# Conformer convolution stage: where the value half of the gated projection is evicted, and how depthwise taps are split between GpSimd and VectorE

A Trainium2 kernel in raw Bass, reviewed for correctness before it was run.

## The reference

~~~python
import math
import jax
import jax.numpy as jnp
from jax import lax
import numpy as np
import jax, jax.numpy as jnp
D_MODEL = 1024
BATCH = 1
SEQ = 512
DEPTH = 2
N_MIXERS = 2
N_POOL_LAYERS = (DEPTH + 1) // 2
N_ATTN_LAYERS = DEPTH // 2
POOL_WINDOWS = (2, 4, 8, 16)
N_POOL_GROUPS = len(POOL_WINDOWS)
POOL_GC = D_MODEL // N_POOL_GROUPS
HEAD_DIM = 64
N_HEADS = D_MODEL // HEAD_DIM
N_KV_HEADS = 4
N_GROUPS = N_HEADS // N_KV_HEADS
WINDOW = 128
BLOCK = 128
QKV_DIM = (N_HEADS + 2 * N_KV_HEADS) * HEAD_DIM
D_FF = 2816
CONV_W = 3
RMS_EPS = 1e-6
def rms_norm(x, g):
    xf = x.astype(jnp.float32)
    y = xf * lax.rsqrt(jnp.mean(xf * xf, axis=-1, keepdims=True) + RMS_EPS)
    return (y * g.astype(jnp.float32)).astype(x.dtype)
def alibi_slopes(n_heads):
    h = jnp.arange(1, n_heads + 1, dtype=jnp.float32)
    return jnp.exp2(-8.0 / n_heads * h)
def pool_mixer(h, w, b, scale):
    B, S, D = h.shape
    hf = h.astype(jnp.float32)
    csum = jnp.cumsum(hf, axis=1)
    t1 = jnp.arange(1, S + 1)
    outs = []
    for gi, win in enumerate(POOL_WINDOWS):
        sl = slice(gi * POOL_GC, (gi + 1) * POOL_GC)
        c = csum[..., sl]
        lo = jnp.pad(c, ((0, 0), (win, 0), (0, 0)))[:, :S]
        count = jnp.minimum(t1, win).astype(jnp.float32)
        mean = (c - lo) / count[None, :, None]
        outs.append(mean - hf[..., sl])
    p = jnp.stack(outs, axis=2).astype(h.dtype)
    y = jnp.einsum('bsgc,gcd->bsgd', p, w) + b
    return y.reshape(B, S, D) * scale
def swa_sink_attention(h, w_qkv, b_qkv, sinks, w_o):
    B, S, _ = h.shape
    nb = S // BLOCK
    qkv = h @ w_qkv + b_qkv
    q = qkv[..., :N_HEADS * HEAD_DIM].reshape(B, nb, BLOCK, N_KV_HEADS, N_GROUPS, HEAD_DIM)
    k = qkv[..., N_HEADS * HEAD_DIM:(N_HEADS + N_KV_HEADS) * HEAD_DIM].reshape(B, S, N_KV_HEADS, HEAD_DIM)
    v = qkv[..., (N_HEADS + N_KV_HEADS) * HEAD_DIM:].reshape(B, S, N_KV_HEADS, HEAD_DIM)
    def band(t):
        tp = jnp.pad(t, ((0, 0), (BLOCK, 0), (0, 0), (0, 0)))[:, :S]
        prev = tp.reshape(B, nb, BLOCK, N_KV_HEADS, HEAD_DIM)
        cur = t.reshape(B, nb, BLOCK, N_KV_HEADS, HEAD_DIM)
        return jnp.concatenate([prev, cur], axis=2)
    kb, vb = band(k), band(v)
    scores = jnp.einsum('bnqkgd,bnskd->bnkgqs', q, kb).astype(jnp.float32) * (HEAD_DIM ** -0.5)
    qi = jnp.arange(BLOCK)[:, None]
    kj = jnp.arange(2 * BLOCK)[None, :]
    dist = qi + BLOCK - kj
    key_pos = jnp.arange(nb)[:, None] * BLOCK - BLOCK + jnp.arange(2 * BLOCK)[None, :]
    mask = ((dist >= 0) & (dist < WINDOW))[None] & (key_pos >= 0)[:, None, :]
    slopes = alibi_slopes(N_HEADS).reshape(N_KV_HEADS, N_GROUPS)
    bias = -slopes[:, :, None, None] * dist.astype(jnp.float32)[None, None]
    scores = jnp.where(mask[None, :, None, None], scores + bias, -jnp.inf)
    sink = sinks.astype(jnp.float32).reshape(N_KV_HEADS, N_GROUPS)[None, None, :, :, None, None]
    m = jnp.maximum(jnp.max(scores, axis=-1, keepdims=True), sink)
    p = jnp.exp(scores - m)
    denom = jnp.sum(p, axis=-1, keepdims=True) + jnp.exp(sink - m)
    probs = (p / denom).astype(v.dtype)
    o = jnp.einsum('bnkgqs,bnskd->bnqkgd', probs, vb).reshape(B, S, N_HEADS * HEAD_DIM)
    return o @ w_o
def conv_glu_ffn(h, w_in, conv_w, conv_b, w_out):
    u = h @ w_in
    c = lax.conv_general_dilated(
        u, conv_w[:, None, :].astype(u.dtype), window_strides=(1,),
        padding=[(CONV_W - 1, 0)], dimension_numbers=('NWC', 'WIO', 'NWC'),
        feature_group_count=2 * D_FF) + conv_b
    a, g = c[..., :D_FF], c[..., D_FF:]
    return (a * jax.nn.silu(g)) @ w_out
def first_inputs(seed: int = 0) -> dict:
    key = jax.random.key(seed)
    ks = jax.random.split(key, 16)
    f32 = jnp.float32
    nrm = lambda k, shape, s: jax.random.normal(k, shape, f32) * s
    return {
        "x": nrm(ks[0], (BATCH, SEQ, D_MODEL), 1.0),
        "pool_w": nrm(ks[1], (N_POOL_LAYERS, N_POOL_GROUPS, POOL_GC, POOL_GC), POOL_GC ** -0.5),
        "pool_b": nrm(ks[2], (N_POOL_LAYERS, N_POOL_GROUPS, POOL_GC), 0.02),
        "pool_scale": 1.0 + nrm(ks[3], (N_POOL_LAYERS, D_MODEL), 0.05),
        "attn_w_qkv": nrm(ks[4], (N_ATTN_LAYERS, D_MODEL, QKV_DIM), D_MODEL ** -0.5),
        "attn_b_qkv": nrm(ks[5], (N_ATTN_LAYERS, QKV_DIM), 0.02),
        "attn_sinks": nrm(ks[6], (N_ATTN_LAYERS, N_HEADS), 0.5),
        "attn_w_o": nrm(ks[7], (N_ATTN_LAYERS, N_HEADS * HEAD_DIM, D_MODEL), (N_HEADS * HEAD_DIM) ** -0.5),
        "norm_mix": 1.0 + nrm(ks[8], (DEPTH, D_MODEL), 0.05),
        "norm_ffn": 1.0 + nrm(ks[9], (DEPTH, D_MODEL), 0.05),
        "ffn_w_in": nrm(ks[10], (DEPTH, D_MODEL, 2 * D_FF), D_MODEL ** -0.5),
        "ffn_conv_w": nrm(ks[11], (DEPTH, CONV_W, 2 * D_FF), CONV_W ** -0.5),
        "ffn_conv_b": nrm(ks[12], (DEPTH, 2 * D_FF), 0.02),
        "ffn_w_out": nrm(ks[13], (DEPTH, D_FF, D_MODEL), D_FF ** -0.5),
        "norm_f": 1.0 + nrm(ks[14], (D_MODEL,), 0.05),
    }
def first_block(x, pool_w, pool_b, pool_scale, attn_w_qkv, attn_b_qkv, attn_sinks, attn_w_o,
              norm_mix, norm_ffn, ffn_w_in, ffn_conv_w, ffn_conv_b, ffn_w_out, norm_f):
    h = x
    for i in range(DEPTH):
        hn = rms_norm(h, norm_mix[i])
        j = i // N_MIXERS
        if i % N_MIXERS == 0:
            mix = pool_mixer(hn, pool_w[j], pool_b[j], pool_scale[j])
        else:
            mix = swa_sink_attention(hn, attn_w_qkv[j], attn_b_qkv[j], attn_sinks[j], attn_w_o[j])
        h = h + mix
        hn = rms_norm(h, norm_ffn[i])
        h = h + conv_glu_ffn(hn, ffn_w_in[i], ffn_conv_w[i], ffn_conv_b[i], ffn_w_out[i])
    return rms_norm(h, norm_f)
DEPTH_2 = 1
N_MIXERS_2 = 4
D_FF_2 = 4 * D_MODEL
CONV_KERNEL = 31
SHORT_CONV = 3
FOX_HEADS = 16
FOX_HEAD_DIM = D_MODEL // FOX_HEADS
Q_BLOCK = 128
GLA_HEADS = 4
GLA_DK = D_MODEL // 2
GLA_DV = D_MODEL
GLA_DK_HEAD = GLA_DK // GLA_HEADS
GLA_DV_HEAD = GLA_DV // GLA_HEADS
GLA_GATE_RANK = 16
GLA_TAU = 16.0
GLA_CHUNK = 64
def _layers_of(m):
    return len(range(m, DEPTH_2, N_MIXERS_2))
def rms_norm_2(x, g):
    x32 = x.astype(jnp.float32)
    y = x32 * lax.rsqrt(jnp.mean(x32 * x32, axis=-1, keepdims=True) + RMS_EPS)
    return (y * g.astype(jnp.float32)).astype(x.dtype)
def layer_norm(x, g, b):
    x32 = x.astype(jnp.float32)
    mu = jnp.mean(x32, axis=-1, keepdims=True)
    xc = x32 - mu
    y = xc * lax.rsqrt(jnp.mean(xc * xc, axis=-1, keepdims=True) + RMS_EPS)
    return (y * g.astype(jnp.float32) + b.astype(jnp.float32)).astype(x.dtype)
def conformer_conv(x, w_in, b_in, conv_w, conv_b, ln_g, ln_b, w_out, b_out):
    a, g = jnp.split(x @ w_in + b_in, 2, axis=-1)
    h = a * jax.nn.sigmoid(g)
    h = lax.conv_general_dilated(
        h, conv_w[:, None, :].astype(h.dtype), window_strides=(1,),
        padding=[(CONV_KERNEL - 1, 0)],
        dimension_numbers=("NWC", "WIO", "NWC"),
        feature_group_count=D_MODEL) + conv_b
    h = jax.nn.silu(layer_norm(h, ln_g, ln_b))
    return h @ w_out + b_out
def short_gated_conv(x, w_in, conv_w, w_out):
    S = x.shape[1]
    gate_b, gate_c, h = jnp.split(x @ w_in, 3, axis=-1)
    u = gate_c * h
    up = jnp.pad(u, ((0, 0), (SHORT_CONV - 1, 0), (0, 0)))
    conv = conv_w[0] * up[:, 0:S]
    for k in range(1, SHORT_CONV):
        conv = conv + conv_w[k] * up[:, k:k + S]
    return (gate_b * conv) @ w_out
def forgetting_attention(x, w_qkv, q_g, k_g, w_f, b_f, w_out):
    Bsz, S, _ = x.shape
    q, k, v = jnp.split(x @ w_qkv, 3, axis=-1)
    heads = lambda t: t.reshape(Bsz, S, FOX_HEADS, FOX_HEAD_DIM).transpose(0, 2, 1, 3)
    q = rms_norm_2(heads(q), q_g)
    k = rms_norm_2(heads(k), k_g)
    v = heads(v)
    log_f = jax.nn.log_sigmoid((x @ w_f + b_f).astype(jnp.float32))
    c = jnp.cumsum(log_f, axis=1).transpose(0, 2, 1)
    n_blk = S // Q_BLOCK
    qb = q.reshape(Bsz, FOX_HEADS, n_blk, Q_BLOCK, FOX_HEAD_DIM).transpose(2, 0, 1, 3, 4)
    cb = c.reshape(Bsz, FOX_HEADS, n_blk, Q_BLOCK).transpose(2, 0, 1, 3)
    starts = jnp.arange(n_blk, dtype=jnp.int32) * Q_BLOCK
    key_pos = jnp.arange(S, dtype=jnp.int32)
    scale = FOX_HEAD_DIM ** -0.5
    def block(args):
        q_i, c_i, start = args
        s = jnp.einsum("bhqd,bhkd->bhqk", q_i, k).astype(jnp.float32) * scale
        s = s + c_i[..., :, None] - c[:, :, None, :]
        q_pos = start + jnp.arange(Q_BLOCK, dtype=jnp.int32)
        s = jnp.where(key_pos[None, :] <= q_pos[:, None], s, -jnp.inf)
        p = jax.nn.softmax(s, axis=-1)
        return jnp.einsum("bhqk,bhkd->bhqd", p.astype(v.dtype), v)
    o = lax.map(block, (qb, cb, starts))
    o = o.transpose(1, 0, 3, 2, 4).reshape(Bsz, S, D_MODEL)
    return o @ w_out
def gated_linear_attention(x, w_in, w_g1, w_g2, b_g, o_g, w_out):
    Bsz, S, _ = x.shape
    q, k, v, r = jnp.split(x @ w_in, [GLA_DK, 2 * GLA_DK, 2 * GLA_DK + GLA_DV], axis=-1)
    log_a = jax.nn.log_sigmoid(((x @ w_g1) @ w_g2 + b_g).astype(jnp.float32)) / GLA_TAU
    nc = S // GLA_CHUNK
    def chunks(t, dh):
        return t.astype(jnp.float32).reshape(Bsz, nc, GLA_CHUNK, GLA_HEADS, dh).transpose(1, 0, 3, 2, 4)
    qc = chunks(q, GLA_DK_HEAD) * (GLA_DK_HEAD ** -0.5)
    kc = chunks(k, GLA_DK_HEAD)
    vc = chunks(v, GLA_DV_HEAD)
    b = jnp.cumsum(chunks(log_a, GLA_DK_HEAD), axis=-2)
    b_last = b[..., -1:, :]
    q_t = qc * jnp.exp(b)
    k_t = kc * jnp.exp(-b)
    k_dec = kc * jnp.exp(b_last - b)
    causal = jnp.tril(jnp.ones((GLA_CHUNK, GLA_CHUNK), dtype=bool))
    att = jnp.where(causal, jnp.einsum("nbhtd,nbhsd->nbhts", q_t, k_t), 0.0)
    o_intra = jnp.einsum("nbhts,nbhse->nbhte", att, vc)
    def step(state, inp):
        q_i, kd_i, v_i, dl_i = inp
        o_i = jnp.einsum("bhtd,bhde->bhte", q_i, state)
        state = state * jnp.exp(dl_i)[..., None] + jnp.einsum("bhsd,bhse->bhde", kd_i, v_i)
        return state, o_i
    s0 = jnp.zeros((Bsz, GLA_HEADS, GLA_DK_HEAD, GLA_DV_HEAD), jnp.float32)
    _, o_inter = lax.scan(step, s0, (q_t, k_dec, vc, b_last[..., 0, :]))
    o = rms_norm_2(o_intra + o_inter, o_g)
    o = o.transpose(1, 0, 3, 2, 4).reshape(Bsz, S, GLA_DV).astype(x.dtype)
    return (o * jax.nn.silu(r)) @ w_out
def squared_relu_mlp(x, w1, w2):
    return jnp.square(jax.nn.relu(x @ w1)) @ w2
def second_inputs(seed: int = 0) -> dict:
    key = jax.random.key(seed)
    ks = iter(jax.random.split(key, 40))
    f32 = jnp.float32
    def nrm(shape, scale):
        return jax.random.normal(next(ks), shape, f32) * scale
    def gain(shape):
        return 1.0 + nrm(shape, 0.05)
    nA, nB, nC, nD = (_layers_of(m) for m in range(N_MIXERS_2))
    D = D_MODEL
    return {
        "x": nrm((BATCH, SEQ, D), 1.0),
        "mix_norm": gain((DEPTH_2, D)),
        "mlp_norm": gain((DEPTH_2, D)),
        "mlp_w1": nrm((DEPTH_2, D, D_FF_2), D ** -0.5),
        "mlp_w2": nrm((DEPTH_2, D_FF_2, D), D_FF_2 ** -0.5),
        "a_w_in": nrm((nA, D, 2 * D), D ** -0.5),
        "a_b_in": nrm((nA, 2 * D), 0.02),
        "a_conv_w": nrm((nA, CONV_KERNEL, D), CONV_KERNEL ** -0.5),
        "a_conv_b": nrm((nA, D), 0.02),
        "a_ln_g": gain((nA, D)),
        "a_ln_b": nrm((nA, D), 0.02),
        "a_w_out": nrm((nA, D, D), D ** -0.5),
        "a_b_out": nrm((nA, D), 0.02),
        "b_w_in": nrm((nB, D, 3 * D), D ** -0.5),
        "b_conv_w": nrm((nB, SHORT_CONV, D), SHORT_CONV ** -0.5),
        "b_w_out": nrm((nB, D, D), D ** -0.5),
        "c_w_qkv": nrm((nC, D, 3 * D), D ** -0.5),
        "c_q_norm": gain((nC, FOX_HEAD_DIM)),
        "c_k_norm": gain((nC, FOX_HEAD_DIM)),
        "c_w_f": nrm((nC, D, FOX_HEADS), 0.1 * D ** -0.5),
        "c_b_f": 2.0 + nrm((nC, FOX_HEADS), 1.0),
        "c_w_out": nrm((nC, D, D), D ** -0.5),
        "d_w_in": nrm((nD, D, 2 * GLA_DK + 2 * GLA_DV), D ** -0.5),
        "d_w_g1": nrm((nD, D, GLA_GATE_RANK), D ** -0.5),
        "d_w_g2": nrm((nD, GLA_GATE_RANK, GLA_DK), GLA_GATE_RANK ** -0.5),
        "d_b_g": nrm((nD, GLA_DK), 0.02),
        "d_o_norm": gain((nD, GLA_DV_HEAD)),
        "d_w_out": nrm((nD, GLA_DV, D), GLA_DV ** -0.5),
    }
def second_block(x, mix_norm, mlp_norm, mlp_w1, mlp_w2,
              a_w_in, a_b_in, a_conv_w, a_conv_b, a_ln_g, a_ln_b, a_w_out, a_b_out,
              b_w_in, b_conv_w, b_w_out,
              c_w_qkv, c_q_norm, c_k_norm, c_w_f, c_b_f, c_w_out,
              d_w_in, d_w_g1, d_w_g2, d_b_g, d_o_norm, d_w_out):
    for i in range(DEPTH_2):
        m, j = i % N_MIXERS_2, i // N_MIXERS_2
        h = rms_norm_2(x, mix_norm[i])
        if m == 0:
            y = conformer_conv(h, a_w_in[j], a_b_in[j], a_conv_w[j], a_conv_b[j],
                               a_ln_g[j], a_ln_b[j], a_w_out[j], a_b_out[j])
        elif m == 1:
            y = short_gated_conv(h, b_w_in[j], b_conv_w[j], b_w_out[j])
        elif m == 2:
            y = forgetting_attention(h, c_w_qkv[j], c_q_norm[j], c_k_norm[j],
                                     c_w_f[j], c_b_f[j], c_w_out[j])
        else:
            y = gated_linear_attention(h, d_w_in[j], d_w_g1[j], d_w_g2[j], d_b_g[j],
                                       d_o_norm[j], d_w_out[j])
        x = x + y
        x = x + squared_relu_mlp(rms_norm_2(x, mlp_norm[i]), mlp_w1[i], mlp_w2[i])
    return x
def setup_inputs(seed=0):
    out = dict(first_inputs(seed))
    for name, value in second_inputs(seed + 1).items():
        if name != "x":
            out[name + "_2"] = value
    return out
def reference(
    x, pool_w, pool_b, pool_scale, attn_w_qkv, attn_b_qkv, attn_sinks, attn_w_o, norm_mix,
    norm_ffn, ffn_w_in, ffn_conv_w, ffn_conv_b, ffn_w_out, norm_f, mix_norm_2, mlp_norm_2,
    mlp_w1_2, mlp_w2_2, a_w_in_2, a_b_in_2, a_conv_w_2, a_conv_b_2, a_ln_g_2, a_ln_b_2,
    a_w_out_2, a_b_out_2, b_w_in_2, b_conv_w_2, b_w_out_2, c_w_qkv_2, c_q_norm_2, c_k_norm_2,
    c_w_f_2, c_b_f_2, c_w_out_2, d_w_in_2, d_w_g1_2, d_w_g2_2, d_b_g_2, d_o_norm_2, d_w_out_2,
):
    x = first_block(
        x, pool_w, pool_b, pool_scale, attn_w_qkv, attn_b_qkv, attn_sinks, attn_w_o, norm_mix,
        norm_ffn, ffn_w_in, ffn_conv_w, ffn_conv_b, ffn_w_out, norm_f,
    )
    return second_block(
        x, mix_norm_2, mlp_norm_2, mlp_w1_2, mlp_w2_2, a_w_in_2, a_b_in_2, a_conv_w_2,
        a_conv_b_2, a_ln_g_2, a_ln_b_2, a_w_out_2, a_b_out_2, b_w_in_2, b_conv_w_2, b_w_out_2,
        c_w_qkv_2, c_q_norm_2, c_k_norm_2, c_w_f_2, c_b_f_2, c_w_out_2, d_w_in_2, d_w_g1_2,
        d_w_g2_2, d_b_g_2, d_o_norm_2, d_w_out_2,
    )
_drawn_inputs = setup_inputs
def setup_inputs(seed=0):
    import zlib
    import numpy as np
    out = dict(_drawn_inputs(seed))
    spreads = {}
    factors = {'attn_b_qkv': 3.691,
     'attn_sinks': 3.156,
     'ffn_conv_b': 3.04,
     'a_b_in_2': 4.511,
     'a_ln_b_2': 5.132,
     'a_b_out_2': 3.093}
    for name, (base, spread) in spreads.items():
        noise = np.random.default_rng([zlib.crc32(name.encode()), seed]).standard_normal(out[name].shape)
        drawn = base * np.exp(spread * noise) if base else spread * noise
        out[name] = jnp.asarray(drawn.astype(out[name].dtype))
    for name, factor in factors.items():
        out[name] = (out[name] * factor).astype(out[name].dtype)
    return out
~~~

## The kernel before

This version passed the check below.

Parts that the change does not touch are left out, as marked.

~~~python
from contextlib import ExitStack
import numpy as np
import concourse.bass as bass
from concourse import mybir
F32 = mybir.dt.float32
F32R = mybir.dt.float32r
ALU = mybir.AluOpType
ACT = mybir.ActivationFunctionType
AX_X = mybir.AxisListType.X
P = 128
D = 1024
T = 512
C = D // P
NBLK = T // P
EPS = 1e-6
WINDOWS = (2, 4, 8, 16)
PAD = max(WINDOWS)
HEADS, KV, HD = 16, 4, 64
REP = HEADS // KV
FF_PAIRS = 2816 // P
FF_PARTS = (8, 8, 6)
MLP_PARTS = (8, 8, 8, 8)
TAPS = 31
PE_TAPS = (8, 6, 6, 8, 8, 8, 14, 18)
SHIFTS = 2
GROUP = P // SHIFTS
GATE_AT = 8
DIAGS = 3
POOL_TAPS = (11, 11, 11, 10, 10, 10, 9, 5)
LATE_TAPS = (0, 6, 10, 13, 13, 13, 8, 0)
LATE_START = (2, 2, 2, 0, 0, 0, 0, 6)
PARTS = 6
SLOTS = 4
AHEAD = 3
KT = 8
MASKED = -1.0e30
OVERLAY = 17584
MIX_STEPS = 16
VEC_PARTS = [("pool_b", C), ("pool_scale", C), ("g_mix0", C), ("g_mix1", C), ("g_ffn0", C), ("g_ffn1", C),
             ("g_final", C), ("g_mix2", C), ("g_mlp2", C), ("b_qkv", 12), ("b_in", 2 * C), ("conv_b", C),
             ("ln_g", C), ("ln_b", C), ("b_out", C), ("sinks", HEADS), ("glu", 2 * FF_PAIRS * 8),
             ("conv_w", C * TAPS)]
VEC = {}
_at = 0
for _name, _n in VEC_PARTS:
    VEC[_name] = _at
    _at += _n
VEC_COLS = _at
CST_DIST, CST_INV, CST_ID = 0, 2 * P, 2 * P + PAD
CST_COLS = CST_ID + P
SLOPE = [float(np.float32(2.0 ** (-8.0 / HEADS * (h + 1)))) for h in range(HEADS)]
QKV_ORDER = (8, 10, 0, 1, 2, 3, 9, 11, 4, 5, 6, 7)
FIRST_UNITS = 6
STEPS = [(pr, n, ih) for pr in range(2) for n in range(NBLK) for ih in range(2)]
QKV_SLOT_TILES, WO_SLOT_TILES = 7, 8
WO_SLOT = 7
WO_HALVES = [(kh, th, c) for kh in range(2) for th in range(2) for c in range(C)]
SPLIT_SLOT = {0: (9,), 1: (10,), 2: (11,), 4: (12,), 5: (13,), 6: (14,), 7: (15,), 12: (16,), 13: (17,), 14: (18,), 15: (19,)}
QKV_EVICT_SLOT = {1: 6, 3: 8}
QKV_EVICT_EARLY = {3: 7, 5: 9, 6: 10, 7: 11}
QKV_OUT_SLOT = {2: 6, 3: 7, 4: 8, 5: 9, 6: 10, 7: 11}
V1_SLOT = 4
HALF_SLOT = 16
class Phase:
    def __init__(self, name, weights, units, tiles, unit, chain):
        self.name, self.weights, self.units, self.tiles = name, weights, units, tiles
        self.unit, self.chain = unit, chain
        self.end_chain = chain + (2 * units if name == "pool" else units)
def plan(w):
    phases, unit, chain = {}, 0, 0
    def add(name, weights, units, tiles):
        nonlocal unit, chain
        phases[name] = ph = Phase(name, weights, units, tiles, unit, chain)
        unit, chain = unit + units, ph.end_chain
    def add_mlp(kind, parts, per_part):
# ... lines 76 to 110 left out
def build(nc, xT, vec_in, cst_in, w_in, out):
    ph, UNITS, CHAINS = plan(w_in)
    order = list(ph.values())
    with ExitStack() as ctx:
        def sb(name, shape, dt=F32, scope=ctx):
            return scope.enter_context(nc.sbuf_tensor(name, shape, dt))
        def sem(name):
            return ctx.enter_context(nc.semaphore(name))
# ... lines 119 to 136 left out
        with ExitStack() as own:
# ... lines 138 to 142 left out
            stat = sb("stat", [P, 6, NBLK * KV, REP], F32, own)
            pair_w = sb("pair_w", [P, SHIFTS, C * TAPS], F32, own)
            pair_id = sb("pair_id", [P, GROUP], F32, own)
        with ExitStack() as own:
            ylo = sb("ylo", [P, C, T], F32R, own)
            yhi = sb("yhi", [P, C, T], F32R, own)
        with ExitStack() as own:
            hv = sb("hv", [P, C, T], F32, own)
            hc = sb("hc", [P, 2, TAPS - 1 + T], F32, own)
            dg = sb("dg", [P, DIAGS, max(PE_TAPS) // SHIFTS, SHIFTS, GROUP], F32, own)
            tapped = sb("tapped", [P, PARTS, T], F32, own)
# ... lines 154 to 165 left out
        rms = sb("rms", [P, T])
        rinv = sb("rinv", [P, T])
        ssum = sb("ssum", [P, 2, T])
        sq = sb("sq", [P, 2, T])
        u = sb("u", [P, 4, 2 + T])
        tmp = sb("tmp", [P, 4, T])
        gate = sb("gate", [P, 2, T])
        prod = sb("prod", [P, 2, T])
        bank = [ctx.enter_context(nc.psum_tensor(f"bank{b}", [P, T], F32)) for b in range(8)]
        acc = bank[0:4]
        norm = bank[4:6]
        taps = bank[5]
        x_in = [sem(f"x_in{q}") for q in range(4)]
        head_loaded = sem("head_loaded")
# ... lines 180 to 184 left out
        chain_done = sem("chain_done")
        acc_free = sem("acc_free")
        setup = sem("setup")
        xh_ready = sem("xh_ready")
# ... lines 189 to 263 left out
        def wait_wo_evicted(eng, j):
            if wo_unit_end(j):
                eng.wait_ge(acc_free, ph["wo"].chain + wo_ends(j))
            else:
                eng.wait_ge(wo_free, j + 1 - wo_ends(j))
        def square_of(c):
            return sq[:, c] if c < 2 else tmp[:, c - 2] if c < 6 else gate[:, c - 6]
        on = slice(PAD, PAD + P + PAD)
        NORMS = ["pool", "ffn0", "qkv", "ffn1", "ain", "mlp"]
        GAIN = {"pool": "g_mix0", "ffn0": "g_ffn0", "qkv": "g_mix1", "ffn1": "g_ffn1", "mlp": "g_mlp2"}
        X = {"ffn0": 0, "qkv": C, "ffn1": 2 * C, "ain": 4 * C, "mlp": 5 * C}
        SS = {"ffn0": 1, "qkv": 10, "ffn1": 19, "ain": 36, "mlp": 36 + 17}
        SQ = {"ffn0": 0, "qkv": 8, "ffn1": 16, "ain": 32, "mlp": 48}
        ND = {"ffn0": 0, "qkv": 1, "ffn1": 2, "ain": 3, "mlp": 5}
        RR = {"pool": 0, "ffn0": 1, "qkv": 2, "ffn1": 3, "ain": 4, "mlp": 7}
# ... lines 279 to 294 left out
        def _(sp):
# ... lines 296 to 321 left out
            def load_pairs():
                w, i = VEC["conv_w"], CST_ID
                for s in range(SHIFTS):
                    rows = slice(s * GROUP, (s + 1) * GROUP)
                    sp.dma_start(pair_id[rows, :], cst_in[0:GROUP, i:i + GROUP]).then_inc(pairs_loaded, 16)
                    for g in range(SHIFTS):
                        n = C * TAPS - s
                        sp.dma_start(pair_w[rows, g, 0:n], vec_in[g * GROUP:(g + 1) * GROUP, w + s:w + s + n])\
                            .then_inc(pairs_loaded, 16)
            def shift_hc(c):
# ... lines 332 to 335 left out
                for g in range(SHIFTS):
                    for s in range(SHIFTS):
                        sp.dma_start(shifted[s * GROUP:(s + 1) * GROUP, c % 2, g, 0:n],
                                     hc[g * GROUP:(g + 1) * GROUP, c % 2, s:s + n]).then_inc(hc_shifted[c % 2], 16)
            def load_conv_stage():
                ain, aout = ph["ain"], ph["aout"]
# ... lines 342 to 358 left out
            for c in range(C):
                sp.wait_ge(acc_free, last.chain + c + 1)
                sp.dma_start(out[:, c, :], res[:, c, :]).then_inc(stored, 16)
            sp.wait_ge(stored, 16 * C)
        @block.gpsimd
        def _(pool):
# ... lines 365 to 382 left out
            for s in range(len(STEPS)):
# ... lines 384 to 386 left out
                nc.gpsimd.tensor_tensor(a, a, stat[:, 5, s, :].rearrange("p (i o) -> p i o", o=1)
                                        .broadcast_to([P, REP, 2 * P - k0]), ALU.mult).then_inc(p_scaled, 1)
            for m in range(2 * C):
                at = slice(m // C * 2 * P, (m // C + 1) * 2 * P)
# ... lines 391 to 396 left out
            for c in range(C):
                if c >= 2:
                    pool.wait_ge(hv_ready, c - 1)
                for k in range(1, POOL_TAPS[c]):
                    a = tapped[:, made % PARTS, :] if k == 1 else prod[:, c % 2, :]
                    pool.wait_ge(tapped_ready, made + k + 1)
# ... lines 403 to 406 left out
                    adds += 1
                made += POOL_TAPS[c]
            pool.wait_ge(xcsq_ready, 4)
            nc.gpsimd.tensor_tensor(square_of(2), square_of(2), square_of(3), ALU.add).then_inc(early_pair, 1)
            add_squares("mlp")
        @block.tensor
        def _(pe):
# ... lines 414 to 417 left out
            def chain(p, i, k, hi, lo):
                chain_no = p.chain + SLOTS * i + k
                pe.wait_ge(lo_done, p.unit + SLOTS * i + k + 1)
                pe.wait_ge(acc_free, chain_no - 3)
                for t in range(p.tiles):
                    w = slice(t * P, (t + 1) * P)
                    mm = three(acc[k][:], whi[:, k, w], wlo[:, k, w], hi[:, t, :], lo[:, t, :],
                               t == 0, t == p.tiles - 1)
                mm.then_inc(chain_done, 1)
            def first_chains(name, norm_name, n=2):
                p = ph[name]
                pe.wait_ge(lo_done, p.unit + n)
                pe.wait_ge(acc_free, p.chain + n - 4)
                for t in range(C):
                    if t == C - 2:
# ... lines 433 to 437 left out
                    for k in range(n):
                        mm = three(acc[k][:], whi[:, k, w], wlo[:, k, w], xh[:, t, :], xl[:, t, :],
                                   t == 0, t == C - 1)
                        if t == C - 1:
# ... lines 442 to 471 left out
            def project_pooled(g):
                pe.wait_ge(x_in[g], 16)
                pe.wait_ge(lo_done, g + 1)
                for h in range(2):
                    n = 2 * g + h
                    if n >= 4:
                        pe.wait_ge(acc_free, n - 3)
                    for e in range(2):
                        b = 2 * h + e
                        for t in range(2):
                            mm = nc.tensor.matmul(acc[n % 4][:, e * 2 * P:(e + 1) * 2 * P],
                                                  res[:, 2 * g + t, b * P:(b + 1) * P], wg[:, g, t, :],
                                                  start=(t == 0), stop=(t == 1))
# ... lines 485 to 492 left out
            def window_mean(c):
                g, o = divmod(c, 2)
                if o == 0:
                    pe.wait_ge(acc_free, 2 * g + 2)
                if c >= 4:
                    pe.wait_ge(pooled, c - 3)
# ... lines 499 to 524 left out
            def scores(s):
# ... lines 526 to 530 left out
                for i in range(2):
                    for half in range(2):
                        rows = slice(HD * half, HD * (half + 1))
                        mm = nc.tensor.matmul(acc[2 + half][:, i * 2 * P + k0:(i + 1) * 2 * P],
                                              qkvT[rows, 4 * pr + 2 * ih + i, n * P:(n + 1) * P],
                                              qkvT[rows, 8 + pr, (n - 1) * P + k0:(n + 1) * P],
# ... lines 537 to 571 left out
            def qkv_tile(x):
                u, t = FIRST_UNITS + x // C, x % C
                k, w = u % SLOTS, slice(t * P, (t + 1) * P)
                if t == 0:
                    pe.wait_ge(lo_done, p.unit + u + 1)
                    pe.wait_ge(acc_free, p.chain + u - 1)
                mm = three(acc[u % 2][:], whi[:, k, w], wlo[:, k, w], xh[:, t, :], xl[:, t, :], t == 0, t == C - 1)
                if t == C - 1:
                    mm.then_inc(chain_done, 1)
            def wo_tile(x):
# ... lines 582 to 588 left out
                if t == 0:
                    pe.wait_ge(lo_done, unit + 1)
                    pe.wait_ge(o_lo, 8 * kh + 4 * th + 4)
                    if j < 2:
                        pe.wait_ge(acc_free, wo.chain - 1 + j)
                    elif last_pass and c in (2, 3):
                        pe.wait_ge(biased, REP * len(STEPS))
# ... lines 596 to 672 left out
            pe.wait_ge(lo_done, p.unit + 2)
            pe.wait_ge(acc_free, p.chain - 2)
            for t in range(C):
                pe.wait_ge(ln_lo, t + 1)
# ... lines 677 to 686 left out
        def _(act):
# ... lines 688 to 716 left out
            def finish(name, norm_name, reads_done):
                p = ph[name]
                def step(i):
                    for k in range(SLOTS):
                        split_hi(p.unit, i, k + AHEAD)
                        act.wait_ge(acc_free, p.chain + SLOTS * i + k + 1)
                        prepare(norm_name, SLOTS * i + k, k % 2, reads_done)
                run(act, step, C // SLOTS)
# ... lines 725 to 728 left out
            def ffn_up(name, layer, buf, first, buffer_free):
                p = ph[name]
                pair_base, act_base, q0 = pair0[name], act0[name], pair0[name] % FF_PAIRS
                def step(i):
                    for b in range(2):
                        pair = pair_base + 2 * i + b
                        for j in range(2):
# ... lines 736 to 739 left out
                            par = VEC["glu"] + ((layer * FF_PAIRS + q0) * 2 + k) * 4 + 16 * i
                            act.wait_ge(acc_free, p.chain + SLOTS * i + k + 1)
                            act.wait_ge(vec_loaded, 16)
                            nc.scalar.activation(tmp[:, k, :], u[:, k, 2:2 + T], ACT.Identity,
# ... lines 744 to 753 left out
            def mlp_up(name, buf, first, buffer_free):
                p, act_base = ph[name], act0[name]
                def step(i):
                    for k in range(SLOTS):
# ... lines 758 to 761 left out
                        act.wait_ge(chain_done, buffer_free)
                        nc.scalar.activation(row(ahi[:, buf], SLOTS * i + k), tmp[:, k, :], ACT.Copy)\
                            .then_inc(act_hi, 1)
                run(act, step, p.units // SLOTS, peel_first=bool(first))
# ... lines 766 to 833 left out
            def qkv_out(u):
                m = QKV_ORDER[u]
                act.wait_ge(acc_free, p.chain + u + 1)
                if m < C:
                    act.wait_ge(q_scales, 2)
                    nc.scalar.activation(row(qkvT, m), tmp[:, u % SLOTS, :], ACT.Identity, bias=qb[:, m:m + 1],
                                         scale=qs[:, m:m + 1]).then_inc(qkv_ready, 1)
                else:
                    nc.scalar.activation(row(qkvT, m), tmp[:, u % SLOTS, :], ACT.Identity, bias=v("b_qkv", m))\
                        .then_inc(qkv_ready, 1)
            def copy_v(pr):
# ... lines 845 to 907 left out
            def diagonals(c):
# ... lines 909 to 912 left out
                for q in range(PE_TAPS[c] // SHIFTS):
                    e = c * TAPS + SHIFTS * q
                    for g in range(SHIFTS):
                        last = nc.scalar.activation(dg[:, c % DIAGS, q, g, :], pair_id[:], ACT.Copy,
                                                    scale=pair_w[:, g, e:e + 1])
                last.then_inc(diag_ready, 1)
            def products(c, ks):
                for k in ks:
                    n = sum(POOL_TAPS[:c]) + k
                    if n >= PARTS:
                        m = n - PARTS
                        cm = next(j for j in range(C) if m < sum(POOL_TAPS[:j + 1]))
                        act.wait_ge(tapped_steps, sum(POOL_TAPS[:cm]) - cm + max(m - sum(POOL_TAPS[:cm]), 1))
                    tap = PE_TAPS[c] + k
                    nc.scalar.activation(tapped[:, n % PARTS, :], hc[:, c % 2, tap:tap + T], ACT.Identity,
                                         scale=v("conv_w", c * TAPS + tap),
                                         bias=v("conv_b", c) if k == 0 else 0.0).then_inc(tapped_ready, 1)
            nc.scalar.activation(eps[:, 3:4], eps[:, 0:1], ACT.Sqrt)
            for c in range(C):
                if c < C - 1:
                    split_hi(p.unit, 0, 2 * c + AHEAD)
                if c == 0:
                    act.wait_ge(rinv_ready, 6)
                    nc.scalar.activation(rms[:], rinv[:], ACT.Sqrt, scale=1.0 / D, bias=eps[:, 1:2])\
                        .then_inc(rms_ready, 1)
                    nc.scalar.activation(r1[:], norm[0][:], ACT.Sqrt, scale=1.0 / D, bias=eps[:, 0:1])\
                        .then_inc(rms_ready, 1)
                    diagonals(0)
                act.wait_ge(acc_free, p.chain + 2 * c + 1)
                nc.scalar.activation(gate[:, c % 2, :], tmp[:, 2 * (c % 2), :], ACT.Sigmoid,
                                     bias=v("b_in", C + c)).then_inc(sig_ready, 1)
                if c < C - 1:
                    split_hi(p.unit, 0, 2 * c + 1 + AHEAD)
                if 1 <= c < C - 1:
                    products(c - 1, range(PARTS, POOL_TAPS[c - 1]))
                act.wait_ge(hc_ready, c + 2)
                if c == C - 1:
                    products(c - 1, range(PARTS, POOL_TAPS[c - 1]))
                products(c, range(min(PARTS, POOL_TAPS[c])))
                if c + 1 < C:
                    diagonals(c + 1)
                else:
                    split_hi(p.unit, 0, 2 * c + AHEAD)
                    split_hi(p.unit, 0, 2 * c + 1 + AHEAD)
            products(C - 1, range(PARTS, POOL_TAPS[C - 1]))
            nc.scalar.activation(eps[:, 4:5], eps[:, 0:1], ACT.Sqrt)
            for c in range(C):
# ... lines 960 to 972 left out
        def _(dve):
            V = nc.vector
# ... lines 975 to 981 left out
            def prepare(name, c):
                gain = col(gfm, c) if name == "ain" else v(GAIN[name], c)
                dve.wait_ge(xh_ready, X[name] + c + 1)
                V.scalar_tensor_tensor(row(xl, c), row(res, c), gain, row(xh, c).bitcast(F32),
                                       op0=ALU.mult, op1=ALU.subtract).then_inc(xl_ready, 1)
            def invert(name, k0):
                dve.wait_ge(rms_ready, RR[name] + 1)
                V.reciprocal(rinv[:], rms[:]).then_inc(rinv_ready, 1)
                if name in SS:
                    V.memset(ssum[:], 0.0).then_inc(ssum_ready, 1)
                dve.wait_ge(rinv_ready, k0)
            def add_residual(p, i, k):
                c = SLOTS * i + k
                dve.wait_ge(chain_done, p.chain + c + 1)
                V.tensor_tensor(row(res, c), acc[k][:], row(res, c), ALU.add).then_inc(acc_free, 1)
            def finish(name, norm_name, out_bias=None):
                p = ph[name]
                def step(i):
                    for k in range(SLOTS):
                        c = SLOTS * i + k
                        if out_bias:
                            V.scalar_tensor_tensor(row(res, c), row(res, c), v("g_final", c), r1[:],
                                                   op0=ALU.mult, op1=ALU.mult).then_inc(x2_ready, 1)
                            dve.wait_ge(x2_ready, c + 1)
                            dve.wait_ge(chain_done, p.chain + c + 1)
                            V.scalar_tensor_tensor(row(res, c), acc[k][:], v(out_bias, c), row(res, c),
                                                   op0=ALU.add, op1=ALU.add).then_inc(acc_free, 1)
                        else:
                            add_residual(p, i, k)
# ... lines 1011 to 1020 left out
            def ffn_up(name, layer, buf, first, rinv_count):
                p = ph[name]
                pair_base, act_base, q0 = pair0[name], act0[name], pair0[name] % FF_PAIRS
                def step(i):
                    for b in range(2):
# ... lines 1026 to 1030 left out
                        for j in range(2):
                            k = 2 * b + j
                            dve.wait_ge(chain_done, p.chain + SLOTS * i + k + 1)
                            V.tensor_tensor(u[:, k, 2:2 + T], acc[k][:], rinv[:], ALU.mult).then_inc(acc_free, 1)
                        for shift, done, before in ((1, tap1_done, tap2_done), (0, tap0_done, tap1_done)):
                            for j in range(2):
                                k = 2 * b + j
                                dve.wait_ge(before, 2 * pair + j + 1)
                                V.scalar_tensor_tensor(tmp[:, k, :], u[:, k, shift:shift + T],
                                                       col(vec, par + 4 * j + shift), tmp[:, k, :],
                                                       op0=ALU.mult, op1=ALU.add).then_inc(done, 1)
                        split_lo(p.unit, i, 2 * b + 1 + AHEAD)
                        dve.wait_ge(gate_ready, pair + 1)
                        V.tensor_tensor(prod[:, b, :], tmp[:, 2 * b, :], gate[:, b, :], ALU.mult)\
                            .then_inc(prod_ready, 1)
                        dve.wait_ge(act_hi, act_base + 2 * i + b + 1)
# ... lines 1047 to 1050 left out
            def mlp_up(name, buf, first, rinv_count):
                p, act_base = ph[name], act0[name]
                def step(i):
                    for k in range(SLOTS):
# ... lines 1055 to 1058 left out
                        dve.wait_ge(chain_done, p.chain + SLOTS * i + k + 1)
                        V.tensor_tensor(u[:, k, 2:2 + T], acc[k][:], rinv[:], ALU.mult).then_inc(acc_free, 1)
                        dve.wait_ge(acc_free, p.chain + SLOTS * i + k + 1)
                        V.scalar_tensor_tensor(tmp[:, k, :], u[:, k, 2:2 + T], 0.0, u[:, k, 2:2 + T],
                                               op0=ALU.max, op1=ALU.mult).then_inc(prod_ready, 1)
                        dve.wait_ge(act_hi, a + 1)
                        V.tensor_tensor(row(alo[:, buf], SLOTS * i + k), tmp[:, k, :],
                                        row(ahi[:, buf], SLOTS * i + k).bitcast(F32), ALU.subtract)\
                            .then_inc(act_lo, 1)
# ... lines 1068 to 1099 left out
            V.tensor_tensor(pbs[:], vec[:, VEC["pool_b"]:VEC["pool_b"] + C],
                            vec[:, VEC["pool_scale"]:VEC["pool_scale"] + C], ALU.mult)
            V.tensor_tensor(gfm[:], vec[:, VEC["g_final"]:VEC["g_final"] + C],
                            vec[:, VEC["g_mix2"]:VEC["g_mix2"] + C], ALU.mult).then_inc(setup, 1)
            def weigh_pooled(g):
                dve.wait_ge(hi_done, g + 1)
                V.tensor_scalar(wg[:, g, 1, :].rearrange("p (o n) -> p o n", o=2),
                                raw[:, g, 0:4 * P].rearrange("p (o t n) -> p o t n", o=2, t=2)[:, :, 1, :],
                                v("g_mix0", 2 * g + 1), None, ALU.mult).then_inc(lo_done, 1)
            def pair_squares(g):
                dve.wait_ge(squared, 2 * g + 2)
                V.tensor_tensor(square_of(2 * g), square_of(2 * g), square_of(2 * g + 1), ALU.add)\
                    .then_inc(pair_summed, 1)
            def evict_pooled(n):
                g, h = divmod(n, 2)
                dve.wait_ge(chain_done, n + 1)
                V.tensor_copy(zT[:, g, 2 * h:2 * h + 2, :], acc[n % 4][:].rearrange("p (b d) -> p b d", b=2))\
                    .then_inc(acc_free, 1)
            def window_weights():
                dve.wait_ge(near_steps, 6)
                for g, win in enumerate(WINDOWS):
                    V.scalar_tensor_tensor(mix[:, 0, g, :], near[:, g + 1, on], 1.0 / win, near[:, 0, on],
                                           op0=ALU.mult, op1=ALU.subtract).then_inc(mix_steps, 1)
                for g, win in enumerate(WINDOWS):
                    e = win - 1
                    V.tensor_tensor(mix[:, 1, g, 0:e], near[:, g + 1, PAD:PAD + e], cst[:, CST_INV:CST_INV + e],
                                    ALU.mult).then_inc(mix_steps, 1)
                dve.wait_ge(mix_steps, 8)
                for g, win in enumerate(WINDOWS):
# ... lines 1129 to 1132 left out
            def weigh_mixed(b):
                V.tensor_scalar(mixed[:, b], mix[:, 0], rinv4[:, b:b + 1], None, ALU.mult).then_inc(mixed_dve, 1)
            def add_pooled(c):
                dve.wait_ge(mean_ready, c + 1)
                dve.wait_ge(res_biased, c + 1)
                V.scalar_tensor_tensor(res[:, c, :], bank[4 + c % 4][:], v("pool_scale", c), res[:, c, :],
                                       op0=ALU.mult, op1=ALU.add).then_inc(pooled, 1)
            weigh_pooled(0)
            weigh_pooled(1)
# ... lines 1142 to 1172 left out
            def qkv_evict(u):
                dve.wait_ge(chain_done, p.chain + u + 1)
                if u >= SLOTS:
                    dve.wait_ge(qkv_ready, u - SLOTS + 1)
                V.tensor_tensor(tmp[:, u % SLOTS, :], acc[u % SLOTS if u < FIRST_UNITS else u % 2][:], rinv[:],
                                ALU.mult).then_inc(acc_free, 1)
            def front(s):
                pr, n, ih = STEPS[s]
# ... lines 1181 to 1184 left out
                for half in range(2):
                    for i in range(2):
                        j, h = 2 * half + i, 8 * pr + REP * half + 2 * ih + i
                        V.tensor_tensor_reduce(out=prob[:, s % 3, j, k0:2 * P],
                                               in0=acc[2 + half][:, i * 2 * P + k0:(i + 1) * 2 * P],
                                               in1=dist[:, k0:2 * P], scale=SLOPE[h], scalar=v("sinks", h),
                                               op0=ALU.add, op1=ALU.max, accum_out=stat[:, 0, s, j:j + 1])\
# ... lines 1192 to 1194 left out
                sinks = vec[:, at:at + 8].rearrange("p (h i) -> p h i", h=2)[:, :, 2 * ih:2 * ih + 2]
                V.tensor_scalar(stat[:, 1, s, :], stat[:, 0, s, :], -1.0, None, ALU.mult).then_inc(max_steps, 1)
                V.tensor_tensor(stat[:, 2, s, :].rearrange("p (h i) -> p h i", h=2), sinks,
                                stat[:, 0, s, :].rearrange("p (h i) -> p h i", h=2), ALU.subtract).then_inc(max_steps, 1)
# ... lines 1199 to 1207 left out
            def prepare_half(m):
# ... lines 1209 to 1211 left out
                V.scalar_tensor_tensor(xl[:, c, at], res[:, c, at], v("g_ffn1", c), xh[:, c, at].bitcast(F32),
                                       op0=ALU.mult, op1=ALU.subtract).then_inc(xl_ready, 1)
            def wo_add(j):
                kh, th, c = WO_HALVES[j]
                if wo_unit_end(j):
                    dve.wait_ge(chain_done, wo.chain + wo_ends(j))
                else:
                    dve.wait_ge(wo_done, j + 1 - wo_ends(j))
                at = acc[j % 2 + 2 * (kh == 1 and th == 1 and c % 4 >= 2)]
                half = res[:, c, th * 2 * P:(th + 1) * 2 * P]
                V.tensor_tensor(half, at[:, 0:2 * P], half, ALU.add)\
                    .then_inc(acc_free if wo_unit_end(j) else wo_free, 1)
            last = len(STEPS) - 1
            dve.wait_ge(vec_loaded, 16)
            dve.wait_ge(cst_loaded, 16)
            dve.wait_ge(q_scales, 1)
            V.tensor_tensor(qb[:], vec[:, VEC["b_qkv"]:VEC["b_qkv"] + C], qs[:], ALU.mult)\
                .then_inc(q_scales, 1)
            for m in range(FIRST_UNITS):
# ... lines 1231 to 1252 left out
                    prepare_half(2 * (s - HALF_SLOT))
                    prepare_half(2 * (s - HALF_SLOT) + 1)
            wo_add(2 * (last + 3 - WO_SLOT) + 1)
            for m in range(2 * (last + 4 - HALF_SLOT), 2 * C):
                if m >= C:
                    wo_add(len(WO_HALVES) - 2 * C + m)
                    if m in (C + 1, C + 3, C + 5):
                        split_lo(wo.unit, 0, C + (m - C) // 2)
                prepare_half(m)
            feed_forward("ffn1", FF_PARTS, 1, "ain", 4)
            p = ph["ain"]
            V.memset(hc[:, :, 0:TAPS - 1], 0.0).then_inc(hc_ready, 1)
            def own_taps(c):
                return range(PE_TAPS[c] + POOL_TAPS[c], TAPS - LATE_TAPS[c])
            def late_taps(c):
                return range(TAPS - LATE_TAPS[c], TAPS)
            def own_tap(c, n, k):
                x, w = hc[:, c % 2, k:k + T], v("conv_w", c * TAPS + k)
                if n == 0:
                    V.tensor_scalar(taps[:], x, w, None, ALU.mult).then_inc(tap_steps, 1)
                    return
                dve.wait_ge(tap_steps, sum(len(own_taps(j)) for j in range(c)) + n)
                V.scalar_tensor_tensor(hv[:, c, :] if n == len(own_taps(c)) - 1 else taps[:], x, w, taps[:],
                                       op0=ALU.mult, op1=ALU.add).then_inc(tap_steps, 1)
            def late_tap(c, n, k):
                x, w, at = hc[:, c % 2, k:k + T], v("conv_w", c * TAPS + k), bank[6 + c % 2][:]
                if n == 0:
                    dve.wait_ge(conv_done, c + 1)
                else:
                    dve.wait_ge(late_steps, sum(LATE_TAPS[:c]) + n)
                V.scalar_tensor_tensor(at, x, w, at, op0=ALU.mult, op1=ALU.add).then_inc(late_steps, 1)
            def collect(c):
                part = prod[:, c % 2, :]
                dve.wait_ge(tapped_steps, sum(POOL_TAPS[:c + 1]) - c - 1)
                if own_taps(c):
                    dve.wait_ge(tap_steps, sum(len(own_taps(j)) for j in range(c + 1)))
                    V.tensor_tensor(hv[:, c, :], part, hv[:, c, :], ALU.add).then_inc(own_added, 1)
                    part = hv[:, c, :]
                    dve.wait_ge(own_added, sum(1 for j in range(c + 1) if own_taps(j)))
                dve.wait_ge(late_steps, sum(LATE_TAPS[:c + 1]))
                dve.wait_ge(conv_done, c + 1)
                V.tensor_tensor(hv[:, c, :], bank[6 + c % 2][:], part, ALU.add).then_inc(hv_ready, 1)
            def evict(c, j):
                k = 2 * (c % 2) + j
                dve.wait_ge(chain_done, p.chain + 2 * c + j + 1)
                V.tensor_tensor(tmp[:, k, :], acc[k][:], rinv[:], ALU.mult).then_inc(acc_free, 1)
            for c in range(C):
                b = c % 2
                if c == 0:
                    split_lo(p.unit, 0, AHEAD)
                    dve.wait_ge(norm_done, ND["ain"] + 2)
                    V.tensor_scalar(rinv[:], norm[0][:], EPS, None, ALU.mult).then_inc(rinv_ready, 1)
                    dve.wait_ge(rinv_ready, 5)
                    V.tensor_tensor(rinv[:], norm[1][:], rinv[:], ALU.add).then_inc(rinv_ready, 1)
                    V.memset(ssum[:], 0.0).then_inc(ssum_ready, 1)
                    dve.wait_ge(rms_ready, RR["ain"] + 1)
                    V.reciprocal(rinv[:], rms[:]).then_inc(rinv_ready, 1)
                    dve.wait_ge(rinv_ready, 7)
                    evict(0, 0)
                evict(c, 1)
                if 0 < c < C - 1:
                    split_lo(p.unit, 0, 2 * c + AHEAD)
                dve.wait_ge(sig_ready, c + 1)
                dve.wait_ge(acc_free, p.chain + 2 * c + 2)
                if c >= 2:
                    dve.wait_ge(tapped_ready, sum(POOL_TAPS[:c - 1]))
                    dve.wait_ge(conv_done, c - 1)
                V.scalar_tensor_tensor(hc[:, b, TAPS - 1:TAPS - 1 + T], tmp[:, 2 * b + 1, :], v("b_in", c),
                                       gate[:, b, :], op0=ALU.add, op1=ALU.mult).then_inc(hc_ready, 1)
                dve.wait_ge(hc_ready, c + 2)
                own, late = own_taps(c), late_taps(c - 1) if c else []
                rounds = max(len(own), LATE_START[c] + len(late))
                issued = [min(n, len(own)) + min(max(n - LATE_START[c], 0), len(late)) for n in range(rounds)]
                split_at = next(n for n in range(rounds) if issued[n] >= 2)
                gate_at = next((n for n in range(rounds) if issued[n] >= GATE_AT), rounds - 1)
                for n in range(rounds):
                    if n == split_at and c < C - 1:
                        split_lo(p.unit, 0, 2 * c + 1 + AHEAD)
                    if n == gate_at and c < C - 1:
                        evict(c + 1, 0)
                    if n < len(own):
                        own_tap(c, n, own[n])
                    if 0 <= n - LATE_START[c] < len(late):
                        late_tap(c - 1, n - LATE_START[c], late[n - LATE_START[c]])
                if c:
                    collect(c - 1)
            collect(C - 1)
            split_lo(p.unit, 0, 2 * C - 2 + AHEAD)
            dve.wait_ge(mean_done, 1)
            for c in range(C):
                V.scalar_tensor_tensor(hv[:, c, :], norm[0][:], -1.0 / D, hv[:, c, :],
                                       op0=ALU.mult, op1=ALU.add).then_inc(xc_ready, 1)
            for n, (c, e) in enumerate(((4, 5), (6, 7), (4, 6))):
                dve.wait_ge(xcsq_ready, 6 if n == 0 else C)
                if n == 2:
                    dve.wait_ge(late_sums, 2)
                V.tensor_tensor(square_of(c), square_of(c), square_of(e), ALU.add).then_inc(late_sums, 1)
            split_lo(p.unit, 0, 2 * C - 1 + AHEAD)
            dve.wait_ge(rms_ready, RR["mlp"])
            V.reciprocal(rinv[:], rms[:]).then_inc(rinv_ready, 1)
            dve.wait_ge(rinv_ready, 8)
            for c in range(C):
                V.tensor_tensor(hv[:, c, :], hv[:, c, :], rinv[:], ALU.mult).then_inc(ln_scaled, 1)
                if c >= 2:
                    dve.wait_ge(ln_hi, c - 1)
                    V.tensor_tensor(ylo[:, c - 2, :], hv[:, c - 2, :], yhi[:, c - 2, :].bitcast(F32),
                                    ALU.subtract).then_inc(ln_lo, 1)
            for c in (C - 2, C - 1):
                dve.wait_ge(ln_hi, c + 1)
                V.tensor_tensor(ylo[:, c, :], hv[:, c, :], yhi[:, c, :].bitcast(F32), ALU.subtract)\
                    .then_inc(ln_lo, 1)
            V.reciprocal(r1[:], r1[:]).then_inc(rinv_ready, 1)
            dve.wait_ge(rinv_ready, 9)
# ... lines 1366 to 1372 left out
def kernel(**inputs):
# ... lines 1374 to 1403 left out
    parts = {
# ... lines 1405 to 1407 left out
        "g_final": _cols(a["norm_f"]), "g_mix2": _cols(a["mix_norm_2"][0]), "g_mlp2": _cols(a["mlp_norm_2"][0]),
        "b_qkv": _cols(bq), "b_in": _cols(a["a_b_in_2"][0]), "conv_b": _cols(a["a_conv_b_2"][0]),
        "ln_g": _cols(a["a_ln_g_2"][0]), "ln_b": _cols(a["a_ln_b_2"][0]), "b_out": _cols(a["a_b_out_2"][0]),
        "sinks": np.broadcast_to(a["attn_sinks"][0], (P, HEADS)), "glu": glu,
        "conv_w": a["a_conv_w_2"][0].reshape(TAPS, C, P).transpose(2, 1, 0).reshape(P, -1),
    }
    vec = np.ascontiguousarray(np.concatenate([parts[name] for name, _ in VEC_PARTS], axis=1))
# ... lines 1415 to 1421 left out
    aps = {k: nc.dram_tensor(k, t.shape, F32, kind="ExternalInput").ap() for k, t in arrays.items()}
    out = nc.dram_tensor("outT", (P, C, T), F32, kind="ExternalOutput").ap()
# ... lines 1424 to 1428 left out
~~~

## The change

The value half of each gated-projection chunk now goes from its accumulator bank into the PSUM scratch bank `taps` instead of into `tmp` in SBUF. The gating instruction then takes one PSUM and one SBUF tensor rather than two SBUF tensors, which keeps VectorE off the SBUF read interface it shares with GpSimd. Chunks 3 and 4 each move one depthwise tap from VectorE's late list to the ScalarE/GpSimd product list, to rebalance the engines.

~~~diff
--- before.py
+++ after.py
@@ -25,10 +25,10 @@
 SHIFTS = 2
 GROUP = P // SHIFTS
 GATE_AT = 8
 DIAGS = 3
-POOL_TAPS = (11, 11, 11, 10, 10, 10, 9, 5)
-LATE_TAPS = (0, 6, 10, 13, 13, 13, 8, 0)
+POOL_TAPS = (11, 11, 11, 11, 11, 10, 9, 5)
+LATE_TAPS = (0, 6, 10, 12, 12, 13, 8, 0)
 LATE_START = (2, 2, 2, 0, 0, 0, 0, 6)
 PARTS = 6
 SLOTS = 4
 AHEAD = 3
@@ -1294,9 +1294,9 @@
                 V.tensor_tensor(hv[:, c, :], bank[6 + c % 2][:], part, ALU.add).then_inc(hv_ready, 1)
             def evict(c, j):
                 k = 2 * (c % 2) + j
                 dve.wait_ge(chain_done, p.chain + 2 * c + j + 1)
-                V.tensor_tensor(tmp[:, k, :], acc[k][:], rinv[:], ALU.mult).then_inc(acc_free, 1)
+                V.tensor_tensor(taps[:] if j else tmp[:, k, :], acc[k][:], rinv[:], ALU.mult).then_inc(acc_free, 1)
             for c in range(C):
                 b = c % 2
                 if c == 0:
                     split_lo(p.unit, 0, AHEAD)
@@ -1316,9 +1316,9 @@
                 dve.wait_ge(acc_free, p.chain + 2 * c + 2)
                 if c >= 2:
                     dve.wait_ge(tapped_ready, sum(POOL_TAPS[:c - 1]))
                     dve.wait_ge(conv_done, c - 1)
-                V.scalar_tensor_tensor(hc[:, b, TAPS - 1:TAPS - 1 + T], tmp[:, 2 * b + 1, :], v("b_in", c),
+                V.scalar_tensor_tensor(hc[:, b, TAPS - 1:TAPS - 1 + T], taps[:], v("b_in", c),
                                        gate[:, b, :], op0=ALU.add, op1=ALU.mult).then_inc(hc_ready, 1)
                 dve.wait_ge(hc_ready, c + 2)
                 own, late = own_taps(c), late_taps(c - 1) if c else []
                 rounds = max(len(own), LATE_START[c] + len(late))
~~~

## The check

The check is the build for the chip, then a run in the instruction-level simulator with its race detector on. The run must end, and the outputs must be finite and agree with the reference within bounds. The ways it can end:

A. it passes
B. a data race: two accesses to the same memory (SBUF, PSUM or DRAM) that nothing orders, a PSUM bank conflict among them
C. a semaphore race: a wait that different increments can meet, or an increment or clear that is not ordered with a wait and can change what the wait sees
D. deadlock or hang: instructions wait on each other for ever, whether the build finds the cycle, the simulator stops, or the run times out
E. NaN or inf turns up in an output or on the way
F. wrong values: finite, but they differ from the reference by more than the check allows
G. a read of memory that was never written or still holds another tile's data, or an access out of bounds
H. the build refuses the kernel: no space, an operand or instruction that the hardware rules do not allow, or a check of the builder such as low-precision accumulation
I. the chip stops the program with an error

## The review, before the run

**Tap coverage.** `own_taps(c)` is `range(PE_TAPS[c] + POOL_TAPS[c], TAPS - LATE_TAPS[c])`.
- For chunks 3 and 4 the split is PE 0–7, products 8–18, own `range(19, 19)` (empty), late 19–30. That is 8+11+12 = 31.
- The own counts over all chunks stay 12, 8, 4, 0, 0, 0, 0, 8. No tap is lost or doubled.

**Counts.**
- The visible waits on `tapped_ready`, `tapped_steps` and `late_steps` are computed from the tuples.
- The products of chunk 3 occupy n = 33..43. The last waits for 33-3+max(37-33,1) = 34 of that ring count (sum 33 minus 3, plus 4). GpSimd's step 4 of chunk 3 needs only the first five products, which were issued before.
- GpSimd enters chunk 3 at `hv_ready` 2, signalled at the end of VectorE's trip 2. ScalarE needs that progress in trip 4, so no cycle appears.
- VectorE's trip 5 needs `tapped_ready` 44. ScalarE issues those products before its own wait for `hc_ready` 6, which VectorE's trip 4 signals.
- Chunks 0 to 2 already ran with eleven products.
- With 12 late taps, `rounds` is 12 in trips 4 and 5, `split_at` is 2 and `gate_at` is 8, so both `next` calls find a value.

**Bank 5.** `taps = bank[5]` is also `norm[1]`.
- In trip 0, VectorE reads `norm[1]` into `rinv` and raises `rinv_ready` to 6. ScalarE waits for 6 before it raises `rms_ready`, and VectorE waits for `rms_ready` before `evict(0, 0)` and `evict(0, 1)`. The norm is consumed before its bank is overwritten.
- ScalarE's `r1` reads `norm[0]`, bank 4. The convolution uses banks 6 and 7.
- The new use in trips 3–6 falls where the bank used to be idle. No PE sum can be held there across the loop, since chunk 7's own taps already overwrote it. A sum in `norm[1]` over centred values needs the mean of all chunks.

**Read after write.** `dve.wait_ge(acc_free, p.chain + 2 * c + 2)` waits for exactly `evict(c, 1)` before the gate reads `taps`. The increment order (c,0), (c,1), (c+1,0) is unchanged.

**Gate read, then first own tap.** The write by `own_tap(c, 0, ...)` follows `dve.wait_ge(hc_ready, c + 2)`, so the gate instruction has finished reading `taps`.

**Least trusted place: the last own tap, then the next `evict(c, 1)`.** The final own tap reads `taps` and writes `hv`. The following trip opens with a write to `taps` that waits only for `chain_done`.
- After trip 1, `collect(0)` issues an add and waits for `own_added`. That completes later on the same in-order engine, so own tap 7 of chunk 1 is finished.
- After trip 2, `collect(1)` and its late taps do the same.
- Trips 3–6 have no own taps, and each `hc_ready` wait orders the reuse. No eviction follows trip 7.
- After trip 0 there is no `collect`. `own_tap(0, 11, 30)` is followed directly by `evict(1, 1)`, and no semaphore orders that read before this write.

This one pair is write-after-read on one VectorE queue. The Trainium skill's VectorE page says an unheld next op may start before the pipe has emptied, and its measured same-engine hazards are reads of fresh writes. Here the older instruction reads each element ahead of the newer one, with the same partitions and walk. Values should hold. A detector that demands a semaphore even for this order would report it. The earlier write by own tap 10 is already covered by the `tap_steps` wait of tap 11.

**Operands.** Each changed instruction has one PSUM tensor input. The PSUM output is fp32, contiguous, 512 columns, one bank. All operands start at partition 0. ScalarE's sigmoid reads only the j=0 slots of `tmp`, which are still written.

**Numerics.** The PSUM scratch is fp32, and moving two taps changes only the order of additions. Every read of `taps` follows a full write, so nothing uninitialised is read.

Chances: A 0.58, B 0.34, C 0.01, D 0.02, E 0.01, F 0.02, G 0.01, H 0.01, I 0.00.
Forecast: A

## The result

The version failed with a data race.

~~~text
RaceCondition: Single-core race (core 0)
WRITE(bank5) without proper synchronization with prior op READ(bank5) which is DVE instruction #954, but this WRITE is only synchronized with DVE instructions through #953.
Prior Instruction I-11211 : DVE TensorScalarPtr wait:S[tap_steps]>=11 out=[dt.float32@hv_set:[[4096, 128], [1, 512]]] in=[dt.float32@hc_set+30:[[1084, 128], [1, 512]], dt.float32@vec_set+530:[[748, 128], [1, 1]], dt.float32@bank5_set:[[512, 128], [1, 512]]] op0=AluOpType.mult reverse0=False op1=AluOpType.add reverse1=False apply_transpose=False is_tensor_scalar_addr=False is_scalar_tensor_tensor=True is_tensor_tensor_scan=False negate_second_output=False  update:S[tap_steps]++1
Current Instruction I-11213 : DVE TensorTensor wait:S[chain_done]>=168 out=[dt.float32@bank5_set:[[512, 128], [1, 512]]] in=[dt.float32@bank3_set:[[512, 128], [1, 512]], dt.float32@rinv_set:[[512, 128], [1, 512]]] op=AluOpType.mult  update:S[acc_free]++1
~~~

## The repair

A later version passed the same check. Against the failing version:

~~~diff
--- before.py
+++ after.py
@@ -1289,18 +1289,20 @@
                     V.tensor_tensor(hv[:, c, :], part, hv[:, c, :], ALU.add).then_inc(own_added, 1)
                     part = hv[:, c, :]
                     dve.wait_ge(own_added, sum(1 for j in range(c + 1) if own_taps(j)))
                 dve.wait_ge(late_steps, sum(LATE_TAPS[:c + 1]))
                 dve.wait_ge(conv_done, c + 1)
                 V.tensor_tensor(hv[:, c, :], bank[6 + c % 2][:], part, ALU.add).then_inc(hv_ready, 1)
             def evict(c, j):
                 k = 2 * (c % 2) + j
                 dve.wait_ge(chain_done, p.chain + 2 * c + j + 1)
+                if j and c:
+                    dve.wait_ge(tap_steps, sum(len(own_taps(e)) for e in range(c)))
                 V.tensor_tensor(taps[:] if j else tmp[:, k, :], acc[k][:], rinv[:], ALU.mult).then_inc(acc_free, 1)
             for c in range(C):
                 b = c % 2
                 if c == 0:
                     split_lo(p.unit, 0, AHEAD)
                     dve.wait_ge(norm_done, ND["ain"] + 2)
                     V.tensor_scalar(rinv[:], norm[0][:], EPS, None, ALU.mult).then_inc(rinv_ready, 1)
                     dve.wait_ge(rinv_ready, 5)
                     V.tensor_tensor(rinv[:], norm[1][:], rinv[:], ALU.add).then_inc(rinv_ready, 1)
~~~

## Why

**The lines at fault.** The change makes `evict(c, 1)` write the scratch bank: `V.tensor_tensor(taps[:] if j else tmp[:, k, :], acc[k][:], rinv[:], ALU.mult)`. The only wait in front of it is `dve.wait_ge(chain_done, p.chain + 2 * c + j + 1)`. That wait concerns the matmuls and says nothing of VectorE's own last read of `taps`.

**The reader.** For chunk 0, `own_taps(0)` is `range(8 + 11, 31 - 0)`, twelve taps with n = 0 to 11. The last, `own_tap(0, 11, 30)`, waits for `tap_steps` 0 + 11, reads `taps`, and writes `hv[:, 0, :]`.

The prior instruction in the message matches it. It has `wait:S[tap_steps]>=11`, `hc_set+30` (tap 30, buffer 0) and `hv_set` with no offset. It also has `vec_set+530`: the parts before `conv_w` add up to 500 columns, and tap 30 of chunk 0 is column 30 after that.

**The writer.** The current instruction writes `bank5_set` from `bank3_set` and `rinv_set`. With c = 1 and j = 1, `k` is 3, so the source is `acc[3]`, which is `bank3`.

**Why nothing lies between them.**
- In trip 0, `late` is empty, so `rounds` is 12, `split_at` is 2 and `gate_at` is 8. No other work falls between tap 10 and tap 11.
- `if c:` skips `collect` in trip 0, so trip 1 opens directly with `evict(1, 1)`.
- The newest VectorE completion that VectorE has waited for is tap 10's, through tap 11's own wait. This fits "only synchronized with DVE instructions through #953", with tap 11 as #954.

**Why the version before passed.** There, `evict(1, 1)` wrote `tmp[:, 3, :]`. The next write of `taps` was `own_tap(1, 0, ...)`, behind `dve.wait_ge(hc_ready, c + 2)`. That wait needs the gate instruction, which is later in the VectorE queue than tap 11. The change moved the first write of `taps` in a trip ahead of this wait.

**The repair.** The two added lines are `if j and c:` and `dve.wait_ge(tap_steps, sum(len(own_taps(e)) for e in range(c)))`. For c = 1 the sum is 12, which only tap 11's increment can reach, so the write now follows the completed read. This is a real order, not an exemption from the check. It cannot block, because the twelve increments come from earlier instructions in the same queue.

For c = 2 the value is 20, and for c = 3 to 7 it is 24. By reading, those trips were already covered:
- in trips 1 and 2, `collect` waits for `own_added` after the own taps;
- trips 3 to 6 have no own taps, and each waits for `hc_ready` after its gate instruction has read `taps`.

So the wait at c = 1 should suffice alone (not run). The `c` part of the guard only omits a wait for 0. Trip 0's eviction is ordered by the `rinv_ready` wait for 7.

**Lines with no part in it.** The new `POOL_TAPS` and `LATE_TAPS`, and the gate instruction that reads `taps[:]`, are unchanged by the repair, and the repaired version passed. Chunk 0 has the same tap counts before and after, so the rebalancing does not touch the reported pair.

**What is not settled.** The run stopped at the race, so it does not show whether the failing version's values were right. Nor does it show whether a second report would have followed without the waits in later trips.

## On a chip

Nothing shown says that the chip would give wrong values here: the pair is a write after a read by two VectorE instructions that walk the same 512 columns of the same bank in one queue. The VectorE page of the Trainium skill says that a next instruction that is not held may start before the pipe has emptied, but the same-engine hazards it reports as measured are reads of fresh writes. That the values would survive is an inference from the older instruction reading each element first (not run).

## The review in hindsight

The review found the exact pair: "`own_tap(0, 11, 30)` is followed directly by `evict(1, 1)`, and no semaphore orders that read before this write." It also noted that tap 10 was already covered, as the message then reported. It still chose A and gave B 0.34.

What went wrong is the weight given after "Values should hold. A detector that demands a semaphore even for this order would report it." Neither sentence is shown false, but the forecast took it as more likely than not that queue order on one engine would satisfy the check. But the check runs the race detector, so right values do not close the question.

The review closed the other reuses of `taps` between trips 0 and 7 with a completed wait: `own_added`, `hc_ready`, `rms_ready`. Among them, only this pair was left to an argument about the pipeline. In the lines printed, the version before does not lean on such an argument for `taps`. VectorE waits on its own `tap_steps` between own taps, and in the version before, every first write of `taps` in a trip came after `dve.wait_ge(hc_ready, c + 2)`. Holding this pair to that standard would have pointed to B before any run.

## What to carry to other kernels

When a change sends a write to a buffer that is already in use, find the last reader of each earlier trip and name the wait that shows it finished, on the same engine too. Here the detector took a VectorE instruction as finished only up to the last completion that VectorE had waited for, and it reported a write after a read in one queue. Check the first trips separately: in trips 1 and 2 `collect` gave the order through a wait that serves its own add, and trip 0 skips it. Moving a write earlier can carry it past a wait that had protected the buffer without being meant for it.
